# A change to a kernel

A Trainium2 kernel in raw Bass. Each change is traced through the code before it is run; then its result is given, and at the end why.

## The inputs

From the reference program:

~~~python
D_MODEL = 1024
BATCH = 1
SEQ = 512
DEPTH = 2
DEC_BATCH = 1
DEC_SEQ = 64
PAST_LEN = 512
CHUNK = 64
N_A_LAYERS = DEPTH // 2
N_B_LAYERS = DEPTH - N_A_LAYERS
MLSTM_HEADS = 8
MLSTM_QK_DIM = D_MODEL // (2 * MLSTM_HEADS)
MLSTM_V_DIM = D_MODEL // MLSTM_HEADS
MLSTM_IN_WIDTH = 2 * MLSTM_HEADS * MLSTM_QK_DIM + MLSTM_HEADS * MLSTM_V_DIM + D_MODEL + 2 * MLSTM_HEADS
GATE_SOFTCAP = 15.0
SB_HEADS = 8
SB_HEAD_DIM = D_MODEL // SB_HEADS
SB_QUERY_BLOCK = 128
D_FF = 2816
CONV_WIDTH = 3
NORM_EPS = 1e-6
NEG_BIG = -1e30
kernel_name = "yoco_mlstm_stickbreaking_convffn_step"
_drawn_inputs = setup_inputs
def setup_inputs(seed: int = 0) -> dict:
    key = jax.random.key(seed)
    ks = jax.random.split(key, 24)
    f32 = jnp.float32
    D = D_MODEL
    def nrm(k, shape, scale):
        return jax.random.normal(k, shape, f32) * scale
    b_gates = jnp.concatenate([nrm(ks[10], (N_A_LAYERS, MLSTM_HEADS), 0.1),
                               3.0 + nrm(ks[11], (N_A_LAYERS, MLSTM_HEADS), 0.1)], axis=-1)
    return {
        'x_prompt': nrm(ks[0], (BATCH, SEQ, D), 1.0),
        'x_sample': nrm(ks[1], (DEC_BATCH, DEC_SEQ, D), 1.0),
        'cache_k': nrm(ks[2], (DEC_BATCH, PAST_LEN, SB_HEADS, SB_HEAD_DIM), 1.0),
        'cache_v': nrm(ks[3], (DEC_BATCH, PAST_LEN, SB_HEADS, SB_HEAD_DIM), 1.0),
        'state_mlstm_c': nrm(ks[4], (N_A_LAYERS, DEC_BATCH, MLSTM_HEADS, MLSTM_QK_DIM, MLSTM_V_DIM), 0.1),
        'state_mlstm_n': nrm(ks[5], (N_A_LAYERS, DEC_BATCH, MLSTM_HEADS, MLSTM_QK_DIM), 0.1),
        'state_mlstm_m': nrm(ks[6], (N_A_LAYERS, DEC_BATCH, MLSTM_HEADS), 0.5),
        'state_ffn_conv': nrm(ks[7], (DEPTH, DEC_BATCH, CONV_WIDTH - 1, D_FF), 1.0),
        'g_mix_norm': 1.0 + nrm(ks[8], (DEPTH, D), 0.02),
        'w_mlstm_in': nrm(ks[9], (N_A_LAYERS, D, MLSTM_IN_WIDTH), D ** -0.5),
        'b_mlstm_gates': b_gates,
        'g_mlstm_out': 1.0 + nrm(ks[12], (N_A_LAYERS, D), 0.02),
        'w_mlstm_out': nrm(ks[13], (N_A_LAYERS, D, D), D ** -0.5),
        'g_kv_norm': 1.0 + nrm(ks[14], (D,), 0.02),
        'w_kv': nrm(ks[15], (D, 2 * D), D ** -0.5),
        'w_sb_q': nrm(ks[16], (N_B_LAYERS, D, D), D ** -0.5),
        'w_sb_o': nrm(ks[17], (N_B_LAYERS, D, D), D ** -0.5),
        'g_ffn_norm': 1.0 + nrm(ks[18], (DEPTH, D), 0.02),
        'w_ffn_up': nrm(ks[19], (DEPTH, D, 2 * D_FF), D ** -0.5),
        'w_ffn_conv': nrm(ks[20], (DEPTH, CONV_WIDTH, D_FF), CONV_WIDTH ** -0.5),
        'b_ffn_conv': nrm(ks[21], (DEPTH, D_FF), 0.02),
        'w_ffn_down': nrm(ks[22], (DEPTH, D_FF, D), D_FF ** -0.5),
        'g_final': 1.0 + nrm(ks[23], (D,), 0.02),
    }
def setup_inputs(seed=0):
    import zlib
    import numpy as np
    out = dict(_drawn_inputs(seed))
    spreads = {}
    factors = {'state_mlstm_n': 64.0,
     'state_mlstm_m': 3.321,
     'g_mlstm_out': 4.769,
     'g_kv_norm': 8.239,
     'b_ffn_conv': 4.036,
     'g_final': 24.25,
     'cache_k': 10.779,
     'g_ffn_norm': 2.749}
    for name, (base, spread) in spreads.items():
        noise = np.random.default_rng([zlib.crc32(name.encode()), seed]).standard_normal(out[name].shape)
        drawn = base * np.exp(spread * noise) if base else spread * noise
        out[name] = __import__('jax').numpy.asarray(drawn.astype(out[name].dtype))
    for name, factor in factors.items():
        out[name] = (out[name] * factor).astype(out[name].dtype)
    return out
~~~

## The kernel

This version passes the check below. Parts that the changes do not touch are left out, as marked.

~~~python
import concourse.bass as bass
from concourse import mybir
from contextlib import ExitStack
P = 128
D = 1024
TP, TS = 512, 64
T = TP + TS
HALF = T // 2
BANK = 512
KT = D // P
H = 8
DK, DV = D // (2 * H), D // H
DH = D // H
PAST = 512
FF = 2816
FT = FF // P
THIRDS = (8, 8, 6)
EPS = 1e-6
CAP = 15.0
NEG_BIG = -1e30
PAIRS = H // 2
IN_BLOCKS, IN_USES = 6, 16
G_LI, G_LF, G_ROWS = 0, 32, 40
C_MIX, C_OUT, C_KV, C_FFN, C_FIN, C_N0 = 0, 16, 24, 32, 48, 56
C_CONV, CONV_ROWS = 60, 88
C_PREV = C_CONV + 2 * CONV_ROWS
C_ALL = C_PREV + 2 * 44
LN_EXP = "natural_log_exp_and_others"
# ... lines 29 to 32 left out
PAR_USE, CONV_USE, GATES_USE = 2, KT + 1, KT + 2
class Pos:
    def __init__(self, const, i=None, stride=0):
        self.const, self.i, self.stride = const, i, stride
    def at(self, k=0, times=1):
        n = (self.const + k) * times
        return n if self.i is None else self.i * (self.stride * times) + n
    def plus(self, k):
        return Pos(self.const + k, self.i, self.stride)
    @property
    def slot(self):
        return self.const % 2
    def turn(self, k=0, times=1):
        n = (self.const // 2 + k) * times
        return n if self.i is None else self.i * (self.stride // 2 * times) + n
class Chain:
    def __init__(self, eng, sem):
        self.eng, self.sem, self.n, self.i, self.k = eng, sem, 0, None, 0
    def link(self, ins):
        ins.then_inc(self.sem, 1)
        self.n += 1
        self.eng.wait_ge(self.sem, self.n if self.i is None else self.i * self.k + self.n)
    def enter(self, i, k):
        self.i, self.k, self.start = i, k, self.n
    def leave(self, turns):
        assert self.n - self.start == self.k, (self.n - self.start, self.k)
        self.i, self.n = None, self.start + self.k * turns
def plan():
    b, u = 0, GATES_USE + 1
    at = {"in": (b, u)}
# ... lines 63 to 78 left out
AT = plan()
LAST_BLOCK = AT["end"][0]
def trunk_kernel(nc, A, O):
    ctx = ExitStack()
    with ctx:
        def sb(name, shape, dt=F32, scope=ctx):
            return scope.enter_context(nc.sbuf_tensor(name, shape, dt))
        def sem(name):
            return ctx.enter_context(nc.semaphore(name))
        def fb(x):
            return x.bitcast(F32)
        x = sb("x", [P, KT, T])
        xh, xl = sb("xh", [P, KT, T], F32R), sb("xl", [P, KT, T], F32R)
        hh, hl = sb("hh", [P, KT, T], F32R), sb("hl", [P, KT, T], F32R)
        wraw = sb("wraw", [P, 2, KT, P])
        whi, wlo = sb("whi", [P, 2, KT, P], F32R), sb("wlo", [P, 2, KT, P], F32R)
        ident, ones = sb("ident", [P, P]), sb("ones", [P, P])
        mean_d, mean_v = sb("mean_d", [P, P]), sb("mean_v", [P, P])
        neg_tri = sb("neg_tri", [P, P])
        neg_tri_r, neg_one_r = sb("neg_tri_r", [P, P], F32R), sb("neg_one_r", [P, P], F32R)
        eps = sb("eps", [P, 1])
        par = sb("par", [P, C_ALL])
        out_half = sb("out_half", [P, KT])
        rstd, rstd_q = sb("rstd", [P, T]), sb("rstd_q", [P, T])
        ssq, sq = sb("ssq", [P, T]), sb("sq", [P, 2, T])
# ... lines 104 to 111 left out
        graw = sb("graw", [P, KT, G_ROWS], scope=setup)
        ghi, glo = sb("ghi", [P, KT, G_ROWS], F32R, setup), sb("glo", [P, KT, G_ROWS], F32R, setup)
        setup.close()
        ml = ExitStack()
# ... lines 116 to 122 left out
        dec, sdec = sb("dec", [P, 4, BANK], scope=ml), sb("sdec", [P, 4, BANK], scope=ml)
        num, nsq = sb("num", [P, 2, T], scope=ml), sb("nsq", [P, T], scope=ml)
        dn, inv = sb("dn", [P, T], scope=ml), sb("inv", [P, T], scope=ml)
        hm = sb("hm", [P, T], scope=ml)
        gwint, gbias = sb("gwint", [H, TS], scope=ml), sb("gbias", [G_ROWS, 1], scope=ml)
# ... lines 128 to 134 stand in the diff
        gb, eb = sb("gb", [P, 2, T], scope=ml), sb("eb", [P, 2, T], scope=ml)
        wint = sb("wint", [P, TS], scope=ml)
        c0s, n0b = sb("c0s", [P, DV], scope=ml), sb("n0b", [P, P], scope=ml)
# ... lines 138 to 147 left out
        sp, prob = sb("sp", [P, 4, BANK], scope=att), sb("prob", [P, 4, BANK], scope=att)
# ... lines 149 to 153 left out
        kfa, qfa, vfa = sb("kfa", [P, 5 * P], scope=att), sb("qfa", [P, T], scope=att), sb("vfa", [P, T], scope=att)
        ktok, vta = sb("ktok", [P, 5, P], scope=att), sb("vta", [P, 2, 5, P], scope=att)
        ck, cv = sb("ck", [P, 4, P], scope=att), sb("cv", [P, 2, 4, P], scope=att)
        ckT = sb("ckT", [P, PAST], scope=att)
        att.close()
        yT = sb("yT", [P, KT, T], scope=late)
        ytok = sb("ytok", [P, 5, D], scope=late)
        factor = sb("factor", [P, 2, 5], scope=late)
        late.close()
        slots = [ctx.enter_context(nc.psum_tensor(f"slot{s}", [P, 2 * BANK], F32)) for s in range(2)]
        Z = ctx.enter_context(nc.psum_tensor("Z", [P, 4 * BANK], F32))
        Zb = Z[:, :].rearrange("p (b n) -> p b n", b=4)
# ... lines 166 to 170 left out
        out_full = sem("out_full")
        out_free = [sem("out_free0"), sem("out_free1")]
        chain_dve, chain_act, chain_pool = sem("chain_dve"), sem("chain_act"), sem("chain_pool")
        passed = sem("passed")
        consts_ready, pads_ready = sem("consts_ready"), sem("pads_ready")
        prow_loaded, conv_loaded = sem("prow_loaded"), sem("conv_loaded")
        x_loaded, g_loaded = sem("x_loaded"), sem("g_loaded")
        gbias_loaded, x2_loaded = sem("gbias_loaded"), sem("x2_loaded")
        g_high, g_split = sem("g_high"), sem("g_split")
        x_high, x_split = sem("x_high"), sem("x_split")
        x_square, x_summed = sem("x_square"), sem("x_summed")
        ms_full, rstd_raw, rstd_ready = sem("ms_full"), sem("rstd_raw"), sem("rstd_ready")
        h_high, h_split = sem("h_high"), sem("h_split")
        gate_dve, gate_act = sem("gate_dve"), sem("gate_act")
        rows_stored, pair_loaded = sem("rows_stored"), sem("pair_loaded")
# ... lines 186 to 191 stand in the diff
        prev_ready, conv_ready = sem("prev_ready"), sem("conv_ready")
        gelu_ready, hid_ready, rows_taken = sem("gelu_ready"), sem("hid_ready"), sem("rows_taken")
        ck_loaded = sem("ck_loaded")
        cv_loaded = [sem("cv_loaded0"), sem("cv_loaded1")]
        z_full, z_abs, z_log, z_kept = sem("z_full"), sem("z_abs"), sem("z_log"), sem("z_kept")
        sp_raw, sp_masked, sp_high, sp_split = sem("sp_raw"), sem("sp_masked"), sem("sp_high"), sem("sp_split")
        last_full, last_split = sem("last_full"), sem("last_split")
        negs_ready = sem("negs_ready")
# ... lines 200 to 206 stand in the diff
            return w.rearrange("(k p) n -> p k n", p=P)
        w_in, w_out = by_rows(A["w_mlstm_in"][0]), by_rows(A["w_mlstm_out"][0])
# ... lines 209 to 211 left out
        K_COL, V_COL = H * DK, 2 * H * DK
        O_COL = V_COL + H * DV
        G_COL = O_COL + D
        def ds(start, size=1):
            return slice(start, start + size) if isinstance(start, int) else bass.ds(start, size)
        def fb(ap):
            return ap.bitcast(F32)
        def tile_of(buf, m):
            return buf[:, ds(m), :].rearrange("p a n -> p (a n)")
        def slot(u):
            return slots[u.slot]
# ... lines 223 to 228 left out
        def full(eng, u):
            eng.wait_ge(out_full, u.at(1))
        def copied(eng, u):
            eng.wait_ge(out_free[u.slot], u.turn(2))
# ... lines 233 to 241 left out
        def scaled(phase, which, s, per=1, k=0):
            return Pos(AT[phase][which] + s.const * per + k, s.i, s.stride * per)
        def B(phase, s, per=1, k=0):
            return scaled(phase, 0, s, per, k)
        def U(phase, s, per=1, k=0):
            return scaled(phase, 1, s, per, k)
        def in_pos(i):
            return Pos(AT["in"][0], i, IN_BLOCKS), Pos(AT["in"][1], i, IN_USES)
# ... lines 250 to 256 stand in the diff
        def att_steps(eng, body):
            body(Pos(0), None)
# ... lines 259 to 265 left out
        def _(dma):
            def load_block(b, src, nk=KT):
                dma.wait_ge(w_split, b.at(1))
                apart(dma)
                dma.dma_start(wraw[:, b.slot, 0:nk, :], src).then_inc(w_loaded[b.slot], 16)
# ... lines 271 to 275 left out
            for at, src, n in ((0, G_COL, 2 * H), (2 * H, G_COL, 2 * H), (G_LF, G_COL + H, H)):
                dma.dma_start(graw[:, :, at:at + n], w_in[:, :, src:src + n]).then_inc(g_loaded, 16)
            with dma.Fori(0, PAIRS) as i:
                b, _ = in_pos(i)
                load_block(b.plus(0), w_in[:, :, ds(i * P + K_COL, P)])
# ... lines 281 to 286 stand in the diff
                    dma.dma_start(gb[:, e, :], rows_d[ds(i * 2 + e), :].broadcast_to([P, T])).then_inc(pair_loaded, 16)
                    dma.dma_start(eb[:, e, :], rows_d[ds(i * 2 + (e + H)), :].broadcast_to([P, T])).then_inc(pair_loaded, 16)
                    dma.dma_start(wint[e * DK:(e + 1) * DK, :],
# ... lines 290 to 296 stand in the diff
            def load_ffn(layer):
                done = 0
                for t, n in enumerate(THIRDS):
                    up, down = ("up", layer, t), ("down", layer, t)
# ... lines 301 to 309 left out
            def load_head(s, c):
# ... lines 311 to 313 left out
                head = ds(s.at(0, P), P)
                cache = [A[name][0].rearrange("(t p) h d -> p t (h d)", p=P) for name in ("cache_k", "cache_v")]
# ... lines 316 to 322 stand in the diff
                load_block(B("kvq", s, 3, 2), w_q[:, :, head])
            att_steps(dma, load_head)
# ... lines 325 to 331 stand in the diff
                    dma.dma_start(O["y_s"][0, :, :], ytok[0:TS, t, :]).then_inc(y_stored, 16)
            dma.wait_ge(y_stored, 5 * 16)
        @block.tensor
        def _(pe):
            mm = nc.tensor.matmul
            def take(u):
                pe.wait_ge(out_free[u.slot], u.turn(1))
            def product(b, u, rh, rl, tiles=None, nk=KT, lh=whi, ll=wlo, rows=P, ks=None):
                ks = range(nk) if ks is None else ks
                if ks[0] == 0:
                    take(u)
                    if b is not None:
                        pe.wait_ge(w_split, b.at(3))
                for k in ks:
                    if tiles is not None:
                        tiles(k)
                    hi = lh[:, b.slot, k, :] if b is not None else lh[:, k, :]
                    lo = ll[:, b.slot, k, :] if b is not None else ll[:, k, :]
                    for half in range(2):
                        out = slot(u)[0:rows, half * BANK:half * BANK + HALF]
                        cols = slice(half * HALF, (half + 1) * HALF)
                        mm(out, hi, rh[:, k, cols], start=(k == 0), stop=False)
                        mm(out, hi, rl[:, k, cols], start=False, stop=False)
                        last = mm(out, lo, rh[:, k, cols], start=False, stop=(k == nk - 1))
                return last
            def weights_product(b, u, rh, rl, tiles=None, nk=KT):
                product(b, u, rh, rl, tiles, nk).then_inc(out_full, 1)
# ... lines 359 to 397 left out
            def by_tokens(to, src, n=5):
                take(to)
                for t in range(n):
                    w = P if t < 4 else TS
                    last = nc.tensor.transpose(slot(to)[0:w, t * P:(t + 1) * P], src[:, t * P:t * P + w], ident[:, :])
                last.then_inc(out_full, 1)
            with pe.Fori(0, PAIRS) as i:
# ... lines 405 to 410 stand in the diff
                for g, src in enumerate((ga, gwin)):
                    for t in range(5):
                        n = P if t < 4 else TS
# ... lines 414 to 424 stand in the diff
                    rows = slice(e * DK, (e + 1) * DK)
                    pe.wait_ge(sdec_ready, i * 2 + (e + 1))
# ... lines 427 to 435 left out
                    if e == 1:
# ... lines 437 to 440 left out
                        mm(slot(to)[:, TP:T], mean_v[:, :], nsq[:, TP:T], start=True, stop=True).then_inc(out_full, 1)
                    pe.wait_ge(sdec_ready, i * 2 + (e + 2))
# ... lines 443 to 459 stand in the diff
                for j in range(4):
                    mm(slot(to)[:, 0:2 * DV + 1], kw[:, j, :], vtok[:, j, :], start=(j == 0), stop=(j == 3))
                mm(slot(to)[:, BANK:BANK + 2 * DV + 1], kw[0:TS, 4, :], vtok[0:TS, 4, :], start=True,
                   stop=True).then_inc(out_full, 1)
                to = u.plus(U_SSQ[1])
                take(to)
# ... lines 466 to 479 stand in the diff
                        weights_product(B(phase, s), U(phase, s), hh, hl)
            def h_tiles(base):
                return lambda k: pe.wait_ge(h_split, 1 + base + k + 1)
            def ffn_products(layer, n, hbase):
                done = 0
                for t, nt in enumerate(THIRDS):
                    up, down = ("up", layer, t), ("down", layer, t)
                    def up_pair(s):
                        first = t == 0 and s.i is None and s.const == 0
                        weights_product(B(up, s, 2, 0), U(up, s, 2, 0), xh, xl, x_tiles_and_stats(n) if first else None)
                        weights_product(B(up, s, 2, 1), U(up, s, 2, 1), xh, xl)
                    first = 2 if t == 0 else 0
# ... lines 492 to 501 left out
            def scores(s):
                if s.const:
# ... lines 504 to 515 stand in the diff
                mm(Zb[:, 3, P + 4 * TS:P + 5 * TS], kfa[:, TP:TP + P], qfa[:, TP:T], start=False,
                   stop=True).then_inc(z_full, 1)
            def keep_sums(c):
                pe.wait_ge(z_kept, c.at(1))
                pe.wait_ge(sp_split, c.at(1))
                for j in range(4):
                    for n, part in enumerate((sph, spl)):
                        for jp in range(j, 4):
                            mm(Zb[:, j, (jp - j) * P:TP - P * j], (neg_tri_r if jp == j else neg_one_r)[:, :],
                               part[:, jp, 0:TP - P * jp], start=(n == 0 and jp == j), stop=(j < 3 and n == 1 and jp == 3))
                target = Zb[:, 3, P:P + 5 * TS].rearrange("p (j n) -> p j n", j=5)
                for n, part in enumerate((sph, spl)):
                    late_keys = part[:, 3, P:P + 5 * TS].rearrange("p (j n) -> p j n", j=5)
                    mm(target, neg_tri_r[:, :], late_keys, start=False, stop=False)
                    for jp in range(1, 5):
                        last = mm(target[:, 0:jp, :], neg_one_r[:, :],
                                  late_keys[:, jp:jp + 1, :].broadcast_to([P, jp, TS]), start=False,
                                  stop=(n == 1 and jp == 4))
                last.then_inc(log_full, 1)
            def values(c, out, done):
                e = c.const % 2
                pe.wait_ge(prob_ready, c.at(1))
                pe.wait_ge(cv_loaded[e], c.turn(1, 16))
                for j in range(4):
                    mm(out[:, j * P:TP], vta[:, e, j, :], prob[:, j, 0:TP - P * j], start=(j == 0), stop=(j == 3))
                for j in range(4):
                    mm(out[:, TP:T], cv[:, e, j, :], prob[:, 3, P + j * TS:P + (j + 1) * TS],
                       start=(j == 0), stop=False)
                mm(out[:, TP:T], vta[:, e, 4, :], prob[:, 3, P + 4 * TS:P + 5 * TS], start=False,
                   stop=True).then_inc(done, 1)
            def att_step(s, c):
                if s is None:
# ... lines 548 to 564 stand in the diff
                    take(att_use(s, S_AV))
                    values(c, slot(att_use(s, S_AV)), out_full)
            pe.wait_ge(negs_ready, 2)
            att_steps(pe, att_step)
            last_head = Pos(H - 1)
            def heads(k):
                if k == H - 2:
                    copied(pe, att_use(last_head, S_AV))
# ... lines 573 to 579 stand in the diff
            pe.wait_ge(rows_taken, 2 * FT + 1)
            for l in range(2):
                nc.tensor.transpose(slot(u)[0:88, l * P:(l + 1) * P],
# ... lines 583 to 602 stand in the diff
            chain = Chain(dve, chain_dve)
            dve.sem_inc(w_split, 2)
            dve.sem_inc(sdec_ready, 1)
# ... lines 606 to 609 left out
            def split(b, gain=None):
                if b.i is None and b.const >= LAST_BLOCK:
                    return
                raw = wraw[:, b.slot, :, :]
# ... lines 614 to 621 left out
            def replace(b, gain=None):
                split(b.plus(2), gain)
            def norm_split(ev, m, gain):
                dve.wait_ge(x_high, ev.at(1))
                lo, xm, hi = tile_of(xl, m), tile_of(x, m), fb(tile_of(xh, m))
                if gain is None:
                    ins = v.tensor_tensor(lo, xm, hi, ALU.subtract)
                else:
                    ins = v.scalar_tensor_tensor(out=lo, in0=xm, scalar=gain, in1=hi,
# ... lines 631 to 641 left out
            def factored(u, out, factor=rstd):
                full(dve, u)
                v.tensor_tensor(two(out), halves(u), two(factor[:, :]), ALU.mult).then_inc(out_free[u.slot], 1)
            v.memset(Z[:, :], 0.0)
            for m in range(KT + 1):
                if m == PAR_USE:
                    full(dve, Pos(PAR_USE))
# ... lines 649 to 654 stand in the diff
                    v.tensor_copy(x[:, m, :], slot(u)[:, 0:T]).then_inc(out_free[u.slot], 1)
# ... lines 656 to 669 stand in the diff
            v.tensor_copy(par[:, C_CONV:C_ALL], slot(u)[:, 0:C_ALL - C_CONV]).then_inc(out_free[u.slot], 1)
# ... lines 671 to 701 left out
            for n, (a, z) in enumerate(groups):
                gate(v.tensor_tensor(gm[:, n:n + 1], gg[:, z - 1:z], nb[:, z - 1:z], ALU.subtract))
            pair_in(*in_pos(0), 1)
# ... lines 705 to 718 stand in the diff
                dve.wait_ge(cols_ready, i + 1)
                for rows, t0, t1 in ((P, 0, 4), (TS, 4, 5)):
                    last = v.tensor_tensor(
# ... lines 722 to 745 left out
                for e in range(2):
                    dve.wait_ge(s_full, i * 2 + (e + 1))
                    dve.wait_ge(dec_ready, i * 2 + (e + 1))
                    for j in range(4):
# ... lines 750 to 755 stand in the diff
                        mean_square(0)
# ... lines 757 to 764 left out
                for e in range(2):
                    rows = slice(e * DK, (e + 1) * DK)
# ... lines 767 to 771 left out
                v.scalar_tensor_tensor(out=nall[:, 1, ds(i)], in0=n0b[:, 0:1], scalar=decay,
                                       in1=slot(to)[:, BANK + 2 * DV:BANK + 2 * DV + 1], op0=ALU.mult,
                                       op1=ALU.add).then_inc(out_free[to.slot], 1)
                mean_square(1)
# ... lines 776 to 785 stand in the diff
                full(dve, u)
                xs = two(tile_of(x, s.at(0)))
                v.tensor_tensor(xs, halves(u), xs, ALU.add).then_inc(out_free[u.slot], 1)
# ... lines 789 to 792 left out
            def ffn_tiles(layer, norm):
                done = 0
                for t, nt in enumerate(THIRDS):
                    first = 2 if t == 0 else 0
                    up, down = ("up", layer, t), ("down", layer, t)
                    def tile(s):
# ... lines 799 to 818 left out
                        chain.link(v.scalar_tensor_tensor(out=acc[:, :], in0=ext[:, 1:T + 3],
                                                          scalar=par[:, ds(tap.at(FT))], in1=acc[:, :],
                                                          op0=ALU.mult, op1=ALU.add))
# ... lines 822 to 831 stand in the diff
                    for f in range(first):
# ... lines 833 to 849 left out
            def att_step(s, c):
# ... lines 851 to 873 left out
                if c is not None:
                    dve.wait_ge(log_full, c.at(1))
                    v.tensor_tensor(prob[:, :, :], prob[:, :, :], Zb[:, :, :], ALU.add).then_inc(log_ready, 1)
                if s is not None:
# ... lines 878 to 883 stand in the diff
                    if s is None:
                        v.tensor_tensor(lo, Z[:, 0:T], hi, ALU.subtract).then_inc(last_split, 1)
# ... lines 886 to 912 stand in the diff
                                      (C_FFN, "g_ffn_norm", "l (t p) -> (l t) p", 16),
# ... lines 914 to 967 left out
            with act.Fori(0, PAIRS) as i:
                b, u = in_pos(i)
                chain.enter(i, 2)
                def decays(e):
# ... lines 972 to 974 left out
                    for j in range(4):
                        a(dec[:, j, 0:TP - P * j], gb[:, e, j * P:TP], ACT.Exp, bias=acol[:, j, e:e + 1])
                    a(dec[:, 3, P:P + TS], gb[:, e, TP:T], ACT.Exp, bias=acol[:, 4, e:e + 1]).then_inc(dec_exp, 1)
# ... lines 978 to 988 stand in the diff
                def den_square(e):
                    act.wait_ge(den_ready, i * 2 + (e + 1))
                    a(inv[:, :], dn[:, :], ACT.Square, scale=EPS ** 0.5).then_inc(den_squared, 1)
# ... lines 992 to 1002 left out
                def values_by_tokens(e):
                    to = u.plus(U_V1T if e else U_V0T)
                    full(act, to)
                    for rows, t0, t1 in ((P, 0, 4), (TS, 4, 5)):
                        last = a(vtok[0:rows, t0:t1, e * DV:(e + 1) * DV],
                                 slot(to)[0:rows, t0 * P:t1 * P].rearrange("p (t d) -> p t d", d=DV), ACT.Copy)
                    last.then_inc(out_free[to.slot], 1)
                values_by_tokens(0)
                values_by_tokens(1)
# ... lines 1012 to 1022 stand in the diff
                for n in range(2):
                    act.dma_start(states[n][ds(i * P, P), :], cst[:, n, :]).then_inc(state_stored, 16)
# ... lines 1025 to 1056 left out
            def by_tokens(to, dst):
                full(act, to)
                for rows, t0, t1 in ((P, 0, 4), (TS, 4, 5)):
                    last = a(dst[0:rows, t0:t1, :], slot(to)[0:rows, t0 * P:t1 * P].rearrange("p (t d) -> p t d", d=P),
                             ACT.Copy)
                last.then_inc(out_free[to.slot], 1)
            p_kv = [O[k][0].rearrange("(t p) h d -> p t (h d)", p=P) for k in ("p_k", "p_v")]
            s_kv = [O[k][0].rearrange("t h d -> t (h d)") for k in ("s_k", "s_v")]
            def store(n, s, u, rows, stored):
# ... lines 1066 to 1068 left out
                act.dma_start(s_kv[n][:, head], rows[0:TS, 4, :]).then_inc(stored, 16)
            act.sem_inc(k_stored, 16)
            act.sem_inc(v_stored, 48)
# ... lines 1072 to 1077 stand in the diff
                    act.wait_ge(log_ready, c.at(1))
                    a(prob[:, :, :], prob[:, :, :], ACT.Exp).then_inc(prob_raw, 1)
# ... lines 1080 to 1088 stand in the diff
                    act.wait_ge(z_full, s.at(1))
                    a(za[:, :, :], Zb[:, :, :], ACT.Abs).then_inc(z_abs, 1)
                    act.wait_ge(z_abs, s.at(1))
# ... lines 1092 to 1114 left out
            full(act, u)
            for n in range(3):
# ... lines 1117 to 1129 stand in the diff
        @block.gpsimd
        def _(pool):
            g = nc.gpsimd
            chain = Chain(pool, chain_pool)
# ... lines 1134 to 1229 left out
def kernel(**inputs):
# ... lines 1231 to 1236 left out
    for name in _INS:
        a = _np.ascontiguousarray(inputs[name])
        arrays[f"in_{name}"] = a
        ins[name] = nc.dram_tensor(f"in_{name}", a.shape, _mybir.dt.from_np(a.dtype), kind="ExternalInput").ap()
# ... lines 1241 to 1245 left out
~~~

## The check

Each version is built for the chip and then run in the instruction-level simulator with its race detector on. The run must end, and the outputs must be finite and agree with the reference within bounds. A version can fail by a data race, a semaphore race, a deadlock, NaN or inf, wrong values, a read of memory that it has not written, or a refusal by the build. The simulator fills memory that was never written with NaN and refuses most reads of bytes that still belong to an earlier tile. The race detector takes semaphore waits and drains, with what follows from them, as order. Queue order serves between TensorE's matmuls and transposes, except in the row-tile case below; on another engine it does not order a compute instruction's write after an earlier compute instruction's read, whatever the distance. It also counts as data races, when nothing orders them, two engines on one PSUM bank and 32-partition quadrant, reads included; two matmuls from different row tiles of one tiling mode into one bank and quadrant; and two Pool instructions in which different Q7 cores both read or both write the same 16 partitions, the cores being counted from each operand's start partition. A wait on an engine's compute instruction covers its earlier compute instructions. Most reads of SBUF or PSUM bytes last written under another tensor's name are refused, padding included.

## Change 1, to the kernel above

~~~diff
--- before.py
+++ after.py
@@ -128,7 +128,7 @@
         gm0 = sb("gm0", [H, 1], scope=ml)
         kf, qf = sb("kf", [P, 5 * P], scope=ml), sb("qf", [P, T], scope=ml)
         vf = sb("vf", [P, 2, T], scope=ml)
-        qw = sb("qw", [P, TS], scope=ml)
+        qw, dsum = sb("qw", [P, TS], scope=ml), sb("dsum", [P, TP], scope=ml)
         vtok = sb("vtok", [P, 5, 2 * DV + 1], scope=ml)
         kw = sb("kw", [P, 5, P], scope=ml)
         acol, wcol = sb("acol", [P, 5, 2], scope=ml), sb("wcol", [P, 5, 2], scope=ml)
@@ -186,6 +186,7 @@
         gT_full, cols_ready, qw_ready = sem("gT_full"), sem("cols_ready"), sem("qw_ready")
         dec_exp, dec_ready = sem("dec_exp"), sem("dec_ready")
         s_full, sdec_ready = sem("s_full"), sem("sdec_ready")
+        den_summed = sem("den_summed")
         num_squared, den_ready, den_squared = sem("num_squared"), sem("den_ready"), sem("den_squared")
         inv_ready, tanh_ready, hm_ready = sem("inv_ready"), sem("tanh_ready"), sem("hm_ready")
         state_stored = sem("state_stored")
@@ -200,7 +201,8 @@
         log_full, log_ready = sem("log_full"), sem("log_ready")
         prob_raw, prob_ready = sem("prob_raw"), sem("prob_ready")
         k_stored, v_stored = sem("k_stored"), sem("v_stored")
-        y_ready, mean_full = sem("y_ready"), sem("mean_full")
+        y_ready, y_full = sem("y_ready"), sem("y_full")
+        y_copied = [sem("y_copied0"), sem("y_copied1")]
         factor_raw, factor_ready = sem("factor_raw"), sem("factor_ready")
         y_stored, tail_stored = sem("y_stored"), sem("tail_stored")
         def by_rows(w):
@@ -250,7 +252,7 @@
         (U_K, U_V0, U_V1, U_V0T, U_Q, U_KT, U_V1T, U_O0, U_NUM0, U_DEN0, U_O1, U_SSQ0, U_NUM1, U_DEN1, U_STATE,
          U_SSQ1) = range(IN_USES)
         U_O, U_NUM, U_DEN, U_SSQ = (U_O0, U_O1), (U_NUM0, U_NUM1), (U_DEN0, U_DEN1), (U_SSQ0, U_SSQ1)
-        S_K, S_V, S_KT, S_Q, S_CKT, S_VT, S_AV = range(7)
+        S_K, S_V, S_CKT, S_KT, S_Q, S_VT, S_AV = range(7)
         def att_use(s, which):
             start = 7 * s.const - 1 if s.const else 0
             return Pos(AT["kvq"][1] + start + which, s.i, 7 * s.stride)
@@ -281,6 +283,7 @@
                 load_block(b.plus(1), w_in[:, :, ds(i * (2 * P) + V_COL, P)])
                 load_block(b.plus(2), w_in[:, :, ds(i * (2 * P) + (V_COL + P), P)])
                 load_block(b.plus(3), w_in[:, :, ds(i * P, P)])
+                load_block(b.plus(4), w_in[:, :, ds(i * (2 * P) + O_COL, P)])
                 dma.wait_ge(h_split, i * 2 + 1)
                 dma.wait_ge(rows_stored, 48)
                 for e in range(2):
@@ -290,7 +293,6 @@
                                   wint_d[ds(i * 2 + e), :].broadcast_to([DK, TS])).then_inc(pair_loaded, 16)
                 dma.dma_start(c0s[:, :], A["state_mlstm_c"].rearrange("l b h k v -> (l b h k) v")[ds(i * P, P), :]
                               ).then_inc(pair_loaded, 16)
-                load_block(b.plus(4), w_in[:, :, ds(i * (2 * P) + O_COL, P)])
                 load_block(b.plus(5), w_in[:, :, ds(i * (2 * P) + (O_COL + P), P)])
             def load_square(phase, w):
                 stepwise(dma, KT, lambda s: load_block(B(phase, s), w[:, :, ds(s.at(0, P), P)]))
@@ -316,7 +318,7 @@
                 start = AT["kvq"][1] + 7 * s.const
                 load_block(B("kvq", s, 3, 0), w_kv[:, :, head])
                 load_block(B("kvq", s, 3, 1), w_kv[:, :, ds(s.at(KT, P), P)])
-                dma.wait_ge(out_full, Pos(start - 2, s.i, 7 * s.stride).at(0))
+                dma.wait_ge(out_full, Pos(start - 3, s.i, 7 * s.stride).at(0))
                 dma.dma_start(ck[:, :, :], cache[0][:, :, head]).then_inc(ck_loaded, 16)
                 dma.wait_ge(out_full, Pos(start - 1, s.i, 7 * s.stride).at(0))
                 dma.dma_start(cv[:, e, :, :], cache[1][:, :, head]).then_inc(cv_loaded[e], 16)
@@ -325,7 +327,10 @@
             load_square("o", w_o)
             load_ffn(1)
             for t in range(5):
-                copied(dma, Pos(AT["end"][1] + 1 + t))
+                if t < 2:
+                    dma.wait_ge(y_copied[t], 1)
+                else:
+                    copied(dma, Pos(AT["end"][1] + t))
                 if t < 4:
                     dma.dma_start(O["y_p"][0, t * P:(t + 1) * P, :], ytok[:, t, :]).then_inc(y_stored, 16)
                 else:
@@ -405,6 +410,11 @@
                 b, u = in_pos(i)
                 for k, use in enumerate((U_K, U_V0, U_V1)):
                     weights_product(b.plus(k), u.plus(use), xh, xl)
+                copied(pe, u.plus(U_V0))
+                by_tokens(u.plus(U_V0T), vf[:, 0, :])
+                weights_product(b.plus(3), u.plus(U_Q), xh, xl)
+                copied(pe, u.plus(U_K))
+                by_tokens(u.plus(U_KT), kf)
                 pe.wait_ge(sdec_ready, i * 2 + 1)
                 pe.wait_ge(gate_act, 5)
                 apart(pe)
@@ -414,11 +424,6 @@
                         last = nc.tensor.transpose(Z[0:n, (g * 5 + t) * H:(g * 5 + t + 1) * H],
                                                    src[:, t * P:t * P + n], ident[0:H, 0:H])
                 last.then_inc(gT_full, 1)
-                copied(pe, u.plus(U_V0))
-                by_tokens(u.plus(U_V0T), vf[:, 0, :])
-                weights_product(b.plus(3), u.plus(U_Q), xh, xl)
-                copied(pe, u.plus(U_K))
-                by_tokens(u.plus(U_KT), kf)
                 copied(pe, u.plus(U_V1))
                 by_tokens(u.plus(U_V1T), vf[:, 1, :])
                 for e in range(2):
@@ -443,17 +448,19 @@
                     if e == 0:
                         copied(pe, u.plus(U_V0T))
                     pe.wait_ge(qw_ready, i + 1)
-                    for which in (U_NUM[e], U_DEN[e]):
-                        to = u.plus(which)
-                        take(to)
-                        values = which == U_NUM[e]
-                        for j in range(4):
-                            mm(slot(to)[:, j * P:TP], vtok[:, j, e * DV:(e + 1) * DV] if values else ones[:, :],
-                               sdec[:, j, 0:TP - P * j], start=(j == 0), stop=(j == 3))
-                        mm(slot(to)[:, TP:T], vtok[:, 4, e * DV:(e + 1) * DV] if values else ones[:, :],
-                           sdec[:, 3, P:P + TS], start=True, stop=False)
-                        mm(slot(to)[:, TP:T], c0s[rows, :] if values else n0b[rows, :], qw[rows, :],
-                           start=False, stop=True).then_inc(out_full, 1)
+                    to = u.plus(U_NUM[e])
+                    take(to)
+                    for j in range(4):
+                        mm(slot(to)[:, j * P:TP], vtok[:, j, e * DV:(e + 1) * DV], sdec[:, j, 0:TP - P * j],
+                           start=(j == 0), stop=(j == 3))
+                    mm(slot(to)[:, TP:T], vtok[:, 4, e * DV:(e + 1) * DV], sdec[:, 3, P:P + TS], start=True, stop=False)
+                    mm(slot(to)[:, TP:T], c0s[rows, :], qw[rows, :], start=False, stop=True).then_inc(out_full, 1)
+                    to = u.plus(U_DEN[e])
+                    take(to)
+                    pe.wait_ge(den_summed, i * 2 + (e + 1))
+                    mm(slot(to)[:, 0:TP], ones[:, :], dsum[:, :], start=True, stop=True)
+                    mm(slot(to)[:, TP:T], ones[:, :], sdec[:, 3, P:P + TS], start=True, stop=False)
+                    mm(slot(to)[:, TP:T], n0b[rows, :], qw[rows, :], start=False, stop=True).then_inc(out_full, 1)
                 to = u.plus(U_STATE)
                 take(to)
                 copied(pe, u.plus(U_KT))
@@ -466,14 +473,16 @@
                 pe.wait_ge(num_squared, i * 2 + 2)
                 mm(slot(to)[:, 0:TP], mean_v[:, :], nsq[:, 0:TP], start=True, stop=True)
                 mm(slot(to)[:, TP:T], mean_v[:, :], nsq[:, TP:T], start=True, stop=True).then_inc(out_full, 1)
-            def square(phase, tiles, between=(None, None)):
-                for m in range(2):
-                    product(B(phase, Pos(m)), U(phase, Pos(m)), hh, hl, tiles if m == 0 else None, ks=range(KT - 1))
-                    if between[m] is not None:
-                        between[m]()
-                for m in range(2):
-                    product(B(phase, Pos(m)), U(phase, Pos(m)), hh, hl, tiles if m == 0 else None,
-                            ks=range(KT - 1, KT)).then_inc(out_full, 1)
+            def square(phase, tiles, before_last=None):
+                def part(m, first, end):
+                    return product(B(phase, Pos(m)), U(phase, Pos(m)), hh, hl, None if m else tiles,
+                                   ks=range(first, end))
+                part(0, 0, KT - 1)
+                part(1, 0, KT // 2)
+                if before_last is not None:
+                    before_last()
+                part(0, KT - 1, KT).then_inc(out_full, 1)
+                part(1, KT // 2, KT).then_inc(out_full, 1)
                 with pe.Fori(0, KT // 2 - 1) as i:
                     for e in range(2):
                         s = Pos(2 + e, i, 2)
@@ -504,12 +513,10 @@
                     pe.wait_ge(log_ready, s.at(0))
                 else:
                     pe.wait_ge(rstd_ready, 1)
-                copied(pe, att_use(s, S_K))
                 copied(pe, att_use(s, S_Q))
                 for j in range(4):
                     mm(Zb[:, j, 0:TP - P * j], kfa[:, j * P:(j + 1) * P], qfa[:, j * P:TP],
                        start=True, stop=(j < 3))
-                copied(pe, att_use(s, S_CKT))
                 for j in range(4):
                     mm(Zb[:, 3, P + j * TS:P + (j + 1) * TS], ckT[:, j * P:(j + 1) * P], qfa[:, TP:T],
                        start=False, stop=False)
@@ -548,17 +555,17 @@
                     return
                 weights_product(B("kvq", s, 3, 0), att_use(s, S_K), xh, xl, x_tiles_and_stats(2) if c is None else None)
                 weights_product(B("kvq", s, 3, 1), att_use(s, S_V), xh, xl)
-                if c is not None:
-                    keep_sums(c)
-                copied(pe, att_use(s, S_K))
-                by_tokens(att_use(s, S_KT), kfa)
-                weights_product(B("kvq", s, 3, 2), att_use(s, S_Q), xh, xl)
                 to = att_use(s, S_CKT)
                 take(to)
                 pe.wait_ge(ck_loaded, s.at(1, 16))
                 for t in range(4):
                     last = nc.tensor.transpose(slot(to)[:, t * P:(t + 1) * P], ck[:, t, :], ident[:, :])
                 last.then_inc(out_full, 1)
+                if c is not None:
+                    keep_sums(c)
+                copied(pe, att_use(s, S_K))
+                by_tokens(att_use(s, S_KT), kfa)
+                weights_product(B("kvq", s, 3, 2), att_use(s, S_Q), xh, xl)
                 by_tokens(att_use(s, S_VT), vfa)
                 scores(s)
                 if c is not None:
@@ -573,7 +580,7 @@
                 if k == H - 1:
                     pe.wait_ge(last_split, 1)
             square("o", heads,
-                   (lambda: keep_sums(last_head), lambda: values(last_head, Z, last_full)))
+                   lambda: (keep_sums(last_head), values(last_head, Z, last_full)))
             ffn_products(1, 3, H + FT)
             u = Pos(AT["end"][1])
             take(u)
@@ -583,20 +590,26 @@
                                     conv_rows[:, l, :, :, :].rearrange("p g r t -> p (g r t)"), ident[:, :])
             nc.tensor.transpose(slot(u)[0:8, 2 * P:3 * P], nall[:, :, :].rearrange("p g i -> p (g i)"),
                                 ident[:, :]).then_inc(out_full, 1)
+            def result(t, out):
+                w = P if t < 4 else TS
+                for m in range(KT):
+                    last = nc.tensor.transpose(out[0:w, m * P:(m + 1) * P], yT[:, m, t * P:t * P + w], ident[:, :])
+                return last
             pe.wait_ge(y_ready, KT)
+            result(0, Z[:, 0:D]).then_inc(y_full, 1)
+            u = Pos(AT["end"][1] + 1)
+            take(u)
+            pe.wait_ge(x_summed, 9 * 4 + 10)
+            mm(slot(u)[:, 4:5], ssq[:, 0:P], mean_d[:, 0:1], start=True, stop=True)
             for t in range(5):
                 w = P if t < 4 else TS
-                u = Pos(AT["end"][1] + 1 + t)
+                last = mm(slot(u)[0:w, t:t + 1], ssq[:, t * P:t * P + w], mean_d[:, 0:1], start=True, stop=True)
+            last.then_inc(out_full, 1)
+            result(1, Z[:, D:2 * D]).then_inc(y_full, 1)
+            for t in range(2, 5):
+                u = Pos(AT["end"][1] + t)
                 take(u)
-                for m in range(KT):
-                    last = nc.tensor.transpose(slot(u)[0:w, m * P:(m + 1) * P], yT[:, m, t * P:t * P + w], ident[:, :])
-                last.then_inc(out_full, 1)
-                if t == 0:
-                    pe.wait_ge(x_summed, 9 * 4 + 10)
-                    for tt in range(5):
-                        wt = P if tt < 4 else TS
-                        last = mm(Z[0:wt, tt:tt + 1], ssq[:, tt * P:tt * P + wt], mean_d[:, 0:1], start=True, stop=True)
-                    last.then_inc(mean_full, 1)
+                result(t, slot(u)).then_inc(out_full, 1)
         @block.vector
         def _(dve):
             v = nc.vector
@@ -649,6 +662,14 @@
                     v.tensor_copy(par[:, 0:C_CONV], slots[0][:, 0:C_CONV]).then_inc(out_free[0], 1)
                     copied(dve, Pos(PAR_USE))
                     chain.link(v.tensor_scalar(out_half[:, :], par[:, C_OUT:C_OUT + KT], 0.5, None, ALU.mult))
+                if m == PAR_USE:
+                    dve.wait_ge(consts_ready, 1)
+                    v.tensor_scalar(neg_one_r[:, :], ones[:, :], -1.0, None, ALU.mult).then_inc(negs_ready, 1)
+                    v.tensor_copy(neg_tri_r[:, :], neg_tri[:, :]).then_inc(negs_ready, 1)
+                    dve.wait_ge(g_loaded, 48)
+                    v.tensor_copy(ghi[:, :, :], graw[:, :, :]).then_inc(g_high, 1)
+                    dve.wait_ge(g_high, 1)
+                    v.tensor_tensor(glo[:, :, :], graw[:, :, :], fb(ghi[:, :, :]), ALU.subtract).then_inc(g_split, 1)
                 if m < KT:
                     u = x_use(m)
                     full(dve, u)
@@ -656,14 +677,6 @@
                 if m >= PAR_USE:
                     done = m - PAR_USE
                     norm_split(Pos(done), done, par[:, C_MIX + done:C_MIX + done + 1])
-                if m == 4:
-                    dve.wait_ge(consts_ready, 1)
-                    v.tensor_scalar(neg_one_r[:, :], ones[:, :], -1.0, None, ALU.mult).then_inc(negs_ready, 1)
-                    v.tensor_copy(neg_tri_r[:, :], neg_tri[:, :]).then_inc(negs_ready, 1)
-                    dve.wait_ge(g_loaded, 48)
-                    v.tensor_copy(ghi[:, :, :], graw[:, :, :]).then_inc(g_high, 1)
-                    dve.wait_ge(g_high, 1)
-                    v.tensor_tensor(glo[:, :, :], graw[:, :, :], fb(ghi[:, :, :]), ALU.subtract).then_inc(g_split, 1)
             norm_split(Pos(KT - 1), KT - 1, par[:, C_MIX + KT - 1:C_MIX + KT])
             u = Pos(CONV_USE)
             full(dve, u)
@@ -705,14 +718,14 @@
             pair_in(*in_pos(0), 2)
             def pair_rest(i):
                 b, u = in_pos(i)
+                v.tensor_scalar(n0b[:, :], ones[:, :], par[:, ds(i + C_N0)], None, ALU.mult)
+                factored(u.plus(U_Q), qf[:, :], rstd_q)
                 dve.wait_ge(gT_full, i + 1)
                 for g, dst in enumerate((acol, wcol)):
                     src = Z[:, g * 5 * H:(g + 1) * 5 * H].rearrange("p (t h) -> p t h", h=H)
                     v.tensor_copy(dst[:, 0:4, :], src[:, 0:4, ds(i * 2, 2)])
                     last = v.tensor_copy(dst[0:TS, 4:5, :], src[0:TS, 4:5, ds(i * 2, 2)])
                 last.then_inc(cols_ready, 1)
-                v.tensor_scalar(n0b[:, :], ones[:, :], par[:, ds(i + C_N0)], None, ALU.mult)
-                factored(u.plus(U_Q), qf[:, :], rstd_q)
                 replace(b.plus(3))
                 to = u.plus(U_KT)
                 full(dve, to)
@@ -750,6 +763,12 @@
                         n = TP - P * j if j < 3 else P + TS
                         last = v.tensor_tensor(sdec[:, j, 0:n], Zb[:, j, 0:n], dec[:, j, 0:n], ALU.mult)
                     last.then_inc(sdec_ready, 1)
+                    dve.wait_ge(sdec_ready, i * 2 + (e + 2))
+                    v.tensor_copy(dsum[:, 0:P], sdec[:, 0, 0:P])
+                    chain.link(v.tensor_tensor(dsum[:, P:TP], sdec[:, 0, P:TP], sdec[:, 1, 0:TP - P], ALU.add))
+                    chain.link(v.tensor_tensor(dsum[:, 2 * P:TP], dsum[:, 2 * P:TP], sdec[:, 2, 0:TP - 2 * P], ALU.add))
+                    v.tensor_tensor(dsum[:, 3 * P:TP], dsum[:, 3 * P:TP], sdec[:, 3, 0:P],
+                                    ALU.add).then_inc(den_summed, 1)
                     factored(u.plus(U_O[e]), tg[:, e, :])
                     replace(b.plus(4 + e))
                     if e == 1:
@@ -776,10 +795,12 @@
                 normalise(1)
                 low(1)
             with dve.Fori(0, PAIRS - 1) as i:
+                chain.enter(i, 4)
                 pair_rest(i)
                 b, u = in_pos(i)
                 for which in range(3):
                     pair_in(b.plus(IN_BLOCKS), u.plus(IN_USES), which)
+            chain.leave(PAIRS - 1)
             pair_rest(PAIRS - 1)
             def residual(phase, s, norm=None, gain=None, next_gain=None):
                 u = U(phase, s)
@@ -822,10 +843,10 @@
                         v.scalar_tensor_tensor(out=acc[:, :], in0=ext[:, 2:T + 4], scalar=par[:, ds(tap.at(2 * FT))],
                                                in1=acc[:, :], op0=ALU.mult, op1=ALU.add).then_inc(conv_ready, 1)
                         factored(uv, val[:, :])
-                        replace(B(up, s, 2, 1))
                         copied(dve, uv)
                         dve.wait_ge(gelu_ready, f.at(1))
                         v.tensor_tensor(hid[:, :], gel[:, :], val[:, :], ALU.mult).then_inc(hid_ready, 1)
+                        replace(B(up, s, 2, 1))
                         dve.wait_ge(hid_ready, f.at(1))
                         dve.wait_ge(h_high, f.at(1 + (H if layer == 0 else 2 * H)))
                         v.tensor_tensor(tile_of(hl, s.at(0)), hid[:, :], fb(tile_of(hh, s.at(0))), ALU.subtract).then_inc(h_split, 1)
@@ -878,6 +899,11 @@
                     replace(B("kvq", s, 3, 1), None if last_head else C_KV)
                     factored(att_use(s, S_Q), qfa[:, :], rstd_q)
                     replace(B("kvq", s, 3, 2), None if last_head else C_KV)
+                if s is not None:
+                    dve.wait_ge(z_abs, s.at(1))
+                    if c is not None:
+                        full(dve, att_use(s, S_AV))
+                    v.tensor_copy(prob[:, :, :], Zb[:, :, :]).then_inc(z_kept, 1)
                 if c is not None:
                     dve.wait_ge(h_high, c.at(1 + H + FT))
                     lo, hi = tile_of(hl, c.at(0)), fb(tile_of(hh, c.at(0)))
@@ -886,27 +912,29 @@
                     else:
                         u = att_use(s, S_AV)
                         v.tensor_tensor(lo, slot(u)[:, 0:T], hi, ALU.subtract).then_inc(out_free[u.slot], 1)
-                if s is not None:
-                    dve.wait_ge(z_abs, s.at(1))
-                    v.tensor_copy(prob[:, :, :], Zb[:, :, :]).then_inc(z_kept, 1)
             att_steps(dve, att_step)
             stepwise(dve, KT, lambda s: residual("o", s, 3, C_FFN + KT))
             ffn_tiles(1, 3)
             dve.wait_ge(factor_raw, 1)
-            mean, raw, out = Z[:, 0:5], factor[:, 0, :], factor[:, 1, :]
+            mean_use = Pos(AT["end"][1] + 1)
+            mean, raw, out = slot(mean_use)[:, 0:5], factor[:, 0, :], factor[:, 1, :]
             chain.link(v.tensor_tensor(out, raw, raw, ALU.mult))
-            chain.link(v.scalar_tensor_tensor(out=out, in0=mean, scalar=EPS, in1=out, op0=ALU.add, op1=ALU.mult))
+            v.scalar_tensor_tensor(out=out, in0=mean, scalar=EPS, in1=out, op0=ALU.add,
+                                   op1=ALU.mult).then_inc(out_free[mean_use.slot], 1)
+            copied(dve, mean_use)
             chain.link(v.tensor_scalar(out, out, -0.5, 1.5, ALU.mult, ALU.add))
             v.tensor_tensor(out, raw, out, ALU.mult).then_inc(factor_ready, 1)
             dve.wait_ge(factor_ready, 1)
-            for t in (1, 3):
-                u = Pos(AT["end"][1] + 1 + t)
-                full(dve, u)
-                v.tensor_scalar(ytok[:, t, :], slot(u)[:, :], out[:, t:t + 1], None, ALU.mult).then_inc(out_free[u.slot], 1)
+            dve.wait_ge(y_full, 2)
+            v.tensor_scalar(ytok[:, 1, :], Z[:, D:2 * D], out[:, 1:2], None, ALU.mult).then_inc(y_copied[1], 1)
+            u = Pos(AT["end"][1] + 3)
+            full(dve, u)
+            v.tensor_scalar(ytok[:, 3, :], slot(u)[:, :], out[:, 3:4], None, ALU.mult).then_inc(out_free[u.slot], 1)
         @block.scalar
         def _(act):
             a = nc.scalar.activation
             chain = Chain(act, chain_act)
+            act.preload_act_table_set(LN_EXP)
             for at, name, dims, n in ((C_MIX, "g_mix_norm", "l (t p) -> (l t) p", 16),
                                       (C_OUT, "g_mlstm_out", "l (t p) -> (l t) p", 8),
                                       (C_KV, "g_kv_norm", "(t p) -> t p", 8),
@@ -978,11 +1006,12 @@
                 def tanh_gate(e):
                     copied(act, u.plus(U_O[e]))
                     a(tg[:, e, :], tg[:, e, :], ACT.Tanh, scale=0.5).then_inc(tanh_ready, 1)
-                def num_den(e):
+                def numerator(e):
                     to = u.plus(U_NUM[e])
                     full(act, to)
                     a(nsq[:, :], slot(to)[:, 0:T], ACT.Square).then_inc(num_squared, 1)
                     a(num[:, e, :], slot(to)[:, 0:T], ACT.Copy).then_inc(out_free[to.slot], 1)
+                def denominator(e):
                     to = u.plus(U_DEN[e])
                     full(act, to)
                     a(dn[:, :], slot(to)[:, 0:T], ACT.Abs).then_inc(out_free[to.slot], 1)
@@ -1012,11 +1041,13 @@
                 decays(0)
                 decays(1)
                 tanh_gate(0)
-                num_den(0)
+                numerator(0)
+                denominator(0)
                 den_square(0)
                 tanh_gate(1)
+                numerator(1)
                 inverse(0)
-                num_den(1)
+                denominator(1)
                 high(0)
                 den_square(1)
                 copied(act, u.plus(U_STATE))
@@ -1072,6 +1103,9 @@
             act.preload_act_table_set(LN_EXP)
             def att_step(s, c):
                 if s is not None:
+                    to = att_use(s, S_CKT)
+                    full(act, to)
+                    a(ckT[:, :], slot(to)[:, 0:PAST], ACT.Copy).then_inc(out_free[to.slot], 1)
                     act.wait_ge(k_stored, s.at(0, 32) + 16)
                     by_tokens(att_use(s, S_KT), ktok)
                 if c is not None:
@@ -1080,9 +1114,6 @@
                 if s is not None:
                     store(0, s, att_use(s, S_KT), ktok, k_stored)
                 if s is not None:
-                    to = att_use(s, S_CKT)
-                    full(act, to)
-                    a(ckT[:, :], slot(to)[:, 0:PAST], ACT.Copy).then_inc(out_free[to.slot], 1)
                     act.wait_ge(v_stored, s.at(0, 32) + 16)
                     by_tokens(att_use(s, S_VT), vta[:, s.const % 2, :, :])
                     store(1, s, att_use(s, S_VT), vta[:, s.const % 2, :, :], v_stored)
@@ -1117,13 +1148,16 @@
                 rows = 88 if n < 2 else 8
                 last = a(tails[0:rows, n, :], slot(u)[0:rows, n * P:(n + 1) * P], ACT.Copy)
             last.then_inc(out_free[u.slot], 1)
-            act.wait_ge(mean_full, 1)
             act.preload_act_table_set(LN_EXP)
-            chain.link(a(factor[:, 0, :], Z[:, 0:5], ACT.Ln, bias=eps[:, 0:1]))
+            u = Pos(AT["end"][1] + 1)
+            full(act, u)
+            chain.link(a(factor[:, 0, :], slot(u)[:, 0:5], ACT.Ln, bias=eps[:, 0:1]))
             a(factor[:, 0, :], factor[:, 0, :], ACT.Exp, scale=-0.5).then_inc(factor_raw, 1)
             act.wait_ge(factor_ready, 1)
-            for t in (0, 2, 4):
-                u = Pos(AT["end"][1] + 1 + t)
+            act.wait_ge(y_full, 1)
+            a(ytok[:, 0, :], Z[:, 0:D], ACT.Copy, scale=factor[:, 1, 0:1]).then_inc(y_copied[0], 1)
+            for t in (2, 4):
+                u = Pos(AT["end"][1] + t)
                 w = P if t < 4 else TS
                 full(act, u)
                 a(ytok[0:w, t, :], slot(u)[0:w, :], ACT.Copy, scale=factor[0:w, 1, t:t + 1]).then_inc(out_free[u.slot], 1)
~~~

### Trace

1. Hunks in order.
- `dsum` [P,512] fp32 joins scope `ml`; `den_summed`, `y_full` and `y_copied` are added; `mean_full` goes.
- The attention uses are renumbered: CKT 2, KT 3, Q 4.
- The load of block `b.plus(4)` moves ahead of the gb/eb loads. The `ck` gate becomes start-3. The y stores of t = 0 and 1 wait on new semaphores.
- PE pair loop: V0T, Q and KT precede the gate transposes into Z. The denominator uses `dsum`.
- `square` gets a new split. `scores` loses two waits. CKT is issued before `keep_sums`. The end phase puts y0 and y1 in Z and the mean in a slot.
- DVE: ghi/glo and neg work at m==2; n0b and Q before the column copies; `dsum` adds and `chain.enter(i, 4)`; ffn `replace` later; the Z copy before the hl split; new finish.
- ACT: table preload, `num_den` split, CKT copied first, new finish.

2. Does `dsum` hold the right sum? Old columns j*P:512 accumulated `sdec[:, j, 0:TP-P*j]`. The new code copies 0:128 of tile 0, adds tile 1 into 128:512, tile 2 into 256:512, and `sdec[:, 3, 0:P]` into 384:512. One ones-matmul over 512 columns equals the four. Samples still take `sdec[:, 3, P:P+TS]` plus n0b, in the second bank. Each output stays within a 2 KiB bank, as the Trainium skill's PSUM page asks. The values agree.

3. Are those adds ordered on DVE? `sdec_ready` starts at 1; i=0, e=0 waits for 2, which this e's multiply supplies; i=3, e=1 waits for 9 = 1+8. The copy and the first add write disjoint columns. The first two adds are linked, so the third reads settled data. The last increments `den_summed`, and PE waits for i*2+e+1, from 1 to 8.

4. Can the next e overwrite `dsum` or `sdec` too soon? DVE first waits `s_full` for i*2+(e+1). PE raises that for e=1 after the e=0 denominator matmul in its queue, and that matmul came after the `den_summed` wait. Both the PE read and the DVE reads are therefore covered. From e=1 to the next pair, the same chain serves.

5. Chain arithmetic: two links per e, two e, so 4 per trip. Waits are i*4+n; `leave` gets n-start == 4 and sets start+12, and the unrolled last pair continues from there. The assertion holds.

6. Is there a cycle at DEN0? It is use 9, slot 1, and needs O0 (use 7) freed by `factored(u.plus(U_O[e]))`, which follows the adds. The adds need only `s_full` and `dec_ready`, both before PE's DEN. No cycle.

7. PE pair order: use numbers stay K0, V0 1, V1 2, V0T 3, Q4, KT5, V1T6. V0T needs V0 copied by DVE; KT needs V0T copied, which ACT does at the loop's start. `pair_in` which=1 splits block b+3 for Q. DVE's Q copy no longer stands behind `gT_full`, so PE can proceed.

8. n0b is now written before `gT_full`. Its readers are PE's DEN0 and DEN1 and DVE's nall update. That update frees STATE (14, slot 0); the next K (16, slot 0) takes it, and DVE's `pair_in` waits K full. These reads are covered.

9. Z after the column copies: earlier, a copied Q implied that DVE had read Z. Now Q is copied first. What stops PE's score matmuls from overwriting Z? KT is freed after `dve.wait_ge(cols_ready, i + 1)`, and O0 takes KT's slot, but the place of O0 relative to the scores, and any `cols_ready` wait, lie in left-out lines 427 to 435. The printed lines establish neither a race nor its closure; this remains a doubt.

10. ACT split: `numerator(1)` overwrites nsq after NUM1 is full, and NUM1 (12) follows SSQ0 (11) on PE, so the reading matmul is covered. `inverse(0)` is not needed for NUM1, which takes O1's slot from DVE. `dn` is still rewritten after `inverse(0)`. No cycle is visible.

11. Moved load of b+4: it waits w_split b+5, met by split b+2 in `pair_in` which=0. That is before any need for gb. Good.

12. Attention numbering: head 0 has K0 V1 CKT2 KT3 Q4 VT5; head 1 has K6 to AV12. PE's issue order matches. KT's take needs V copied, which covers later use of vfa. Q's take needs CKT copied, so ckT is complete before `scores`. `copied(pe, att_use(s, S_K))` stands before KT. Thus both removed waits are implied.

13. ck: for head 1, start-3 is AT+4, past CKT full at AT+3. For head 2 it is AT+11; head 1's CKT is use AT+8, full at AT+9. The overwrite is safe and the threshold reachable in the previous step. ckT's overwrite is covered by CKT full, behind the previous scores in PE's queue.

14. The Z copy into prob: `values(c)` reads prob, hence `full(dve, att_use(s, S_AV))`. PE reaches AV from scores and `prob_ready(c)`, never from z_kept(s), which the next `keep_sums` needs. No deadlock. ACT's Abs read is ordered by `z_abs`, so the two engines do not meet on a Z bank.

15. `square`: m=0 runs k 0..6, m=1 runs 0..3, then the callback, m=0 k=7 behind `heads(7)`, m=1 k 4..7. Start and stop occur once per group, in different slots, and out_full rises in use order. m=1 reads only tiles already awaited.

16. Ffn `replace` later: hid's earlier read is covered through conv_ready and gelu_ready. PE's next block is split later, but gelu does not depend on that. The m==2 block needs g_loaded 48; what the DMA queue does just before graw is left out, and the printed graw loads wait on no split.

17. Finish: mean is end+1. Column 4 is filled on all 128 partitions first, then rows 0:64 are rewritten, so `slot[:, 0:5]` has no unwritten row. ACT Ln, then factor_raw, then the DVE read that frees the slot; `copied(dve, mean_use)` orders `out`. Uses end+2, +3, +4 serve t=2, 3, 4, with takes met by tails, mean and t=2. y0 sits in Z banks 0-1 (ACT), y1 in banks 2-3 (DVE): disjoint. Stores wait `y_copied[t]` or `copied(end+t)`. `last_split` and `prob_ready` cover Z's former readers of the attention phase.

18. Growth is 2 KiB in `ml`, whose total cannot be formed. The operands added are legal: one PSUM input per DVE instruction and fp32 throughout.

19. No fault follows from the printed lines. The weakest spot is the column copies of Z against the next score matmuls (step 9), a possible data race. The riskiest new access whose closure is visible is the overwrite of prob, closed by `full(dve, att_use(s, S_AV))`. The forecast is that the version passes.

Verdict before the run: it passes the check (chance of passing: 77 in 100).

### Result

The version passed the check.

## Why change 1 passed

A near version produced NaN or inf:

~~~text
NonfiniteError: dt.float32@slot1_set:[[1024, 128], [1, 5]]_acted has 35 nan elements, 5.46875%
~~~

From that version to this one:

~~~diff
--- before.py
+++ after.py
@@ -601,4 +601,5 @@
             take(u)
             pe.wait_ge(x_summed, 9 * 4 + 10)
+            mm(slot(u)[:, 4:5], ssq[:, 0:P], mean_d[:, 0:1], start=True, stop=True)
             for t in range(5):
                 w = P if t < 4 else TS
~~~

The result holds most narrowly at the final mean. ACT takes `ACT.Ln` of `slot(u)[:, 0:5]` on all 128 partitions, but for `t` = 4 the mean matmul writes only `slot(u)[0:w, t:t + 1]` with `w` = 64. Rows 64 to 127 of column 4 would keep what an earlier use left in slot 1. The added `mm(slot(u)[:, 4:5], ssq[:, 0:P], mean_d[:, 0:1], start=True, stop=True)` first fills all 128 rows with mean squares, which are not negative; the token-4 matmul, also with `start=True`, then overwrites rows 0 to 63.

The near version differs by that line alone. Its message names a `slot1` activation with 35 NaN elements; 35 of 128 × 5 = 640 is 5.46875 %. Only 64 elements lacked a fresh write, so NaN in 35 of them points to the logarithm of negative leftovers, likely of an earlier product, rather than to NaN fill. This sign reading is likely; the message prints no rows.

The deciding rule comes from the code: the read spans more rows than the last write. Before the change the mean lay in `Z[:, 0:5]`, where rows 64 to 127 of column 4 were stale too. What kept them harmless is in left-out lines, likely positive values from the norm statistics.

On a chip. No chip run of this version is shown, and a pass in the simulator leaves that open.

The trace in hindsight. The forecast was right. Step 17 decided it: column 4 is filled on all 128 partitions before rows 0:64 are rewritten. Step 6 is false in "use 9, slot 1": `AT["in"]` starts at use `GATES_USE + 1` = 11, so DEN0 is 20, slot 0. Step 8 is false in "STATE (14, slot 0)" and "K (16, slot 0)": these are 25 and 27, slot 1. The uses compared still share a slot, so both closures stand. Step 9's doubt about Z after the column copies rested on left-out lines; the result settles it for the checker, which reported no race there. Step 16 left the queue before the graw loads unseen; the run ended, so no deadlock arose.

To carry over. When a partial-height result moves to another PSUM buffer and is read at full height, check what the unwritten rows hold there: leftovers that were harmless in the old buffer may be negative in the new one and turn a logarithm into NaN.
